# A change to a kernel

A Trainium2 kernel in Tile for eight cores. Each change is traced through the code before it is run; then its result is given, and at the end why.

## The inputs

From the reference program:

~~~python
D_MODEL = 1024
BATCH = 1
SEQ = 2048
DEPTH = 1
D_MIX = D_MODEL
HEAD_DIM = 64
N_Q_HEADS = 8
N_KV_HEADS = 2
Q_PER_KV = N_Q_HEADS // N_KV_HEADS
D_ATTN = N_Q_HEADS * HEAD_DIM
D_CONV = D_MIX - D_ATTN
CONV_WIDTH = 31
WINDOW = 128
BLOCK = 128
N_BUCKETS = 32
MAX_EXACT = N_BUCKETS // 2
MAX_DISTANCE = 128
D_FF = int(math.ceil(8 * D_MODEL / 3 / 256) * 256)
EPS = 1e-6
D_Q = N_Q_HEADS * HEAD_DIM
D_KV = N_KV_HEADS * HEAD_DIM
D_IN = D_Q + 2 * D_KV + 2 * D_CONV
kernel_name = "hymba_conformer_swa_sink_hybrid"
_drawn_inputs = setup_float32
def setup_float32(seed: int = 0) -> dict:
    key = jax.random.key(0)
    ks = jax.random.split(key, 20)
    f = jnp.float32
    nrm = lambda k, shp, sc: jax.random.normal(k, shp, f) * sc
    gain = lambda k, n: 1.0 + 0.05 * jax.random.normal(k, (n,), f)
    return {
        "x": jax.random.normal(ks[0], (BATCH, SEQ, D_MODEL), f),
        "mix_pre_g": gain(ks[1], D_MODEL),
        "mix_post_g": gain(ks[2], D_MODEL),
        "ffn_pre_g": gain(ks[3], D_MODEL),
        "ffn_post_g": gain(ks[4], D_MODEL),
        "w_in": nrm(ks[5], (D_MODEL, D_IN), D_MODEL ** -0.5),
        "conv_dw": nrm(ks[6], (CONV_WIDTH, D_CONV), CONV_WIDTH ** -0.5),
        "conv_dw_b": nrm(ks[7], (D_CONV,), 0.02),
        "conv_ln_g": gain(ks[8], D_CONV),
        "conv_ln_b": nrm(ks[9], (D_CONV,), 0.02),
        "w_conv_pw": nrm(ks[10], (D_CONV, D_CONV), D_CONV ** -0.5),
        "attn_sinks": nrm(ks[11], (N_Q_HEADS,), 0.5),
        "rel_bias": nrm(ks[12], (N_BUCKETS, N_Q_HEADS), 0.5),
        "w_out": nrm(ks[13], (D_MIX, D_MODEL), D_MIX ** -0.5),
        "w_gate": nrm(ks[14], (D_MODEL, D_FF), D_MODEL ** -0.5),
        "w_up": nrm(ks[15], (D_MODEL, D_FF), D_MODEL ** -0.5),
        "w_down": nrm(ks[16], (D_FF, D_MODEL), D_FF ** -0.5),
    }
def setup_float32(seed=0):
    import zlib
    import numpy as np
    out = dict(_drawn_inputs(seed))
    spreads = {}
    factors = {'conv_ln_b': 3.676, 'attn_sinks': 8.0}
    for name, (base, spread) in spreads.items():
        noise = np.random.default_rng([zlib.crc32(name.encode()), seed]).standard_normal(out[name].shape)
        drawn = base * np.exp(spread * noise) if base else spread * noise
        out[name] = __import__('jax').numpy.asarray(drawn.astype(out[name].dtype))
    for name, factor in factors.items():
        out[name] = (out[name] * factor).astype(out[name].dtype)
    return out
def setup_inputs():
    return {k: jnp.asarray(v).astype(jnp.bfloat16) for k, v in setup_float32(0).items()}
~~~

## The kernel

This version passes the check below.

~~~python
import math
import ml_dtypes
import numpy as np
import concourse.bass as bass
from concourse import mybir
from concourse.libnrt import PhysicalAddress, get_dma_mask_from_physical, logical_to_physical_core_id
BF = mybir.dt.bfloat16
F32 = mybir.dt.float32
ACTF = mybir.ActivationFunctionType
ALU = mybir.AluOpType
AX = mybir.AxisListType
ET = mybir.EngineType
P = 128
D = 1024
DFF = 2816
NJ = DFF // P
FA = 1920
EPS = 1e-6
NEG = -1e30
def input_shard_spec():
    return {}
def _bucket(d):
    if d < 16:
        return d
    v = 16 + int(math.log(d / 16) / math.log(128 / 16) * 16)
    return min(v, 31)
def _consts():
    bf = ml_dtypes.bfloat16
    c = np.zeros((P, 352), np.float32)
    c[:, 0:128] = np.eye(P)
    c[:, 128:256] = np.eye(P)[::-1]
    for p in range(P):
        c[p, 256 + p % 32] = 1.0
    for j in range(4):
        for m in range(8):
            c[4 * m + j, 288 + j * 8 + m] = 0.5
    e = np.zeros((33, 384), np.float32)
    for i in range(384):
        d = 255 - i
        if 0 <= d < 128:
            e[_bucket(d), i] = 1.0
        else:
            e[32, i] = 1.0
    f = np.zeros((8, P, 2), np.float32)
    f[1:, :, 0] = 1.0
    f[0, :, 1] = NEG
    return c.astype(bf), e.astype(bf), f
def kernel(tc, ins, outs):
    nc = tc.nc
    with nc.allow_non_contiguous_dma(reason="small parameter vectors"):
        with (
            tc.tile_pool(name="sb", bufs=1) as sb,
            tc.tile_pool(name="wk", bufs=2) as wk,
            tc.tile_pool(name="psum", bufs=1, space=bass.MemoryType.PSUM) as pp,
        ):
            _body(tc, nc, ins, outs[0], sb, wk, pp)
def _body(tc, nc, ins, out, sb, wk, pp):
    x = ins["x"]
    cst_np, e_np, f_np = _consts()
    cst_d = nc.inline_tensor(cst_np, name="cst_d")
    e_d = nc.inline_tensor(e_np, name="e_d")
    f_d = nc.inline_tensor(f_np, name="f_d")
    r_d = nc.dram_tensor("rline", (8, 384), BF)
    pid = nc.sync.partition_id()
    pe, ve, ac, po = nc.tensor, nc.vector, nc.scalar, nc.gpsimd
    def ps(shape, tag, dt=F32):
        return pp.tile(shape, dt, name="ps_" + tag, tag=tag, bufs={"A": 2, "B": 2, "S": 2, "T": 1, "C": 1}[tag])
    def tl(shape, name, dt=BF, tag=None):
        return sb.tile(shape, dt, name=name, tag=tag or name, bufs=1)
    win = tl([P, 8, 1792], "win", tag="big")
    wg = tl([P, 8, FA], "wg", tag="wgt")
    wu = tl([P, 8, FA], "wu")
    ar1 = tl([P, 8192], "ar1", tag="arena1")
    ar2 = tl([P, 8192], "ar2", tag="arena2")
    wo = tl([P, 8, D], "wo", tag="arena3")
    prob = ar1[:, 0:4096].rearrange("p (b h k) -> p b h k", b=2, h=8)
    hb1 = ar1[:, 4096:6144].rearrange("p (h k) -> p h k", h=8)
    hb0 = ar1[:, 6144:7168].rearrange("p (h k) -> p h k", h=8)
    xh = ar1[:, 7168:8192]
    wd = ar2[:, 0:4096].rearrange("p (m c) -> p m c", c=32)
    xT = ar2[:, 4096:7168].rearrange("p (c t) -> p c t", c=8)
    sq = ar2[:, 7168:8192].rearrange("p (c t) -> p c t", c=4)
    cst = tl([P, 352], "cst")
    ident, anti = cst[:, 0:128], cst[:, 128:256]
    xo = tl([P, 2, D], "xo")
    hnT = tl([P, 8, 256], "hnT")
    gpost = tl([P, 2, D], "gpost")
    gpre = tl([P, 2, 8], "gpre")
    nhalf = tl([P, 4], "nhalf", F32)
    wpw = tl([P, 4, 512], "wpw")
    ew = tl([33, 384], "ew")
    rba = tl([33, 8], "rba")
    dwn = tl([32, 512], "dwn")
    flg = tl([P, 2], "flg", F32)
    cvec = tl([P, 3, 4], "cvec")
    snk = tl([P, 8], "snk")
    rsb = tl([8, 384], "rsb")
    win_d = ins["w_in"].rearrange("(p c) n -> p c n", c=8)
    wg_d = ins["w_gate"].rearrange("(p c) n -> p c n", c=8)
    wu_d = ins["w_up"].rearrange("(p c) n -> p c n", c=8)
    order = tc.manual_schedule(engines={ET.PE, ET.SP, ET.DVE, ET.Activation, ET.Pool})
    order.__enter__()
    ac.dma_start(out=rba[0:32, :], in_=ins["rel_bias"][:, :])
    ac.dma_start(out=ew[:], in_=e_d[:, :])
    ac.dma_start(out=cst[:], in_=cst_d[:, :])
    ac.dma_start(out=gpre[:, 0, :], in_=ins["mix_pre_g"].rearrange("(p c) -> p c", c=8))
    nc.sync.dma_start(out=xo[:, 0, :], in_=x[0, bass.ds(pid * 256, 128), :])
    nc.sync.dma_start(out=xo[:, 1, :], in_=x[0, bass.ds(pid * 256 + 128, 128), :])
    nc.sync.dma_start(out=xh, in_=x[0, bass.ds((pid * 256 + 1920) % 2048, 128), :])
    nc.sync.dma_start(out=win[:, :, 512:768], in_=win_d[:, :, 512:768])
    zer = tl([P, 512], "zer")
    ve.memset(zer[:], 0.0)
    ve.memset(dwn[:], 0.0)
    ve.memset(rba[32:33, :], NEG)
    ve.memset(nhalf[:], -0.5)
    po.dma_start(out=dwn[1:32, :], in_=ins["conv_dw"][:, :])
    def warm(n, tag="B"):
        wps = ps([P, 512], tag)
        for _ in range(n):
            pe.matmul(wps[:], lhsT=zer[:, 0:128], rhs=zer[:], start=True, stop=True)
    warm(5)
    rps = ps([8, 384], "C")
    pe.matmul(rps[:], lhsT=rba[:], rhs=ew[:], start=True, stop=True)
    ve.tensor_copy(rsb[:], rps[:])
    nc.sync.dma_start(out=r_d[:, :], in_=rsb[:])
    nc.sync.dma_start(out=flg[:], in_=f_d[bass.ds(pid, 1), :, :].rearrange("a p f -> (a p) f"))
    nc.sync.dma_start(out=win[:, :, 0:512], in_=win_d[:, :, 0:512])
    nc.sync.dma_start(out=hb1, in_=bass.AP(r_d, 0, [[1, P], [384, 8], [1, 256]]))
    for lo in (0, 256):
        for base in (1280, 768):
            nc.sync.dma_start(
                out=win[:, :, base + lo : base + lo + 256], in_=win_d[:, :, base + lo : base + lo + 256]
            )
    po.dma_start(out=snk[:], in_=ins["attn_sinks"][:].unsqueeze(0).to_broadcast([P, 8]))
    for i, n in enumerate(["conv_dw_b", "conv_ln_g", "conv_ln_b"]):
        po.dma_start(out=cvec[:, i, :], in_=ins[n].rearrange("(c p) -> p c", p=P))
    po.dma_start(out=gpre[:, 1, :], in_=ins["ffn_pre_g"].rearrange("(p c) -> p c", c=8))
    nc.sync.dma_start(out=wo[0:64, 0:4, :], in_=ins["w_out"][0:256, :].rearrange("(g p) n -> p g n", p=64))
    nc.sync.dma_start(out=wo[64:128, 0:4, :], in_=ins["w_out"][256:512, :].rearrange("(g p) n -> p g n", p=64))
    nc.sync.dma_start(out=wpw[:], in_=ins["w_conv_pw"].rearrange("(c p) n -> p c n", p=P))
    nc.sync.dma_start(out=wo[:, 4:8, :], in_=ins["w_out"][512:1024, :].rearrange("(c p) n -> p c n", p=P))
    nc.sync.dma_start(out=gpost[:, 0, :], in_=ins["mix_post_g"][:].unsqueeze(0).to_broadcast([P, D]))
    for a, b in ((0, 640), (640, 1280), (1280, 1920)):
        nc.sync.dma_start(out=wg[:, :, a:b], in_=wg_d[:, :, a:b])
        nc.sync.dma_start(out=wu[:, :, a:b], in_=wu_d[:, :, a:b])
    nc.sync.dma_start(out=gpost[:, 1, :], in_=ins["ffn_post_g"][:].unsqueeze(0).to_broadcast([P, D]))
    warm(2)
    wsp = ps([P, 16, 8], "C")
    for g in range(16):
        for j in range(4):
            pe.matmul(
                wsp[32 * j : 32 * j + 32, g, :],
                lhsT=dwn[:, 32 * g : 32 * g + 32],
                rhs=cst[0:32, 288 + 8 * j : 296 + 8 * j],
                start=True, stop=True,
            )
    wsc = tl([P, 128], "wsc")
    gpf = tl([P, 2, 8], "gpf", F32)
    cv = tl([P, 3, 4], "cv", F32)
    nsnk = tl([P, 8], "nsnk", F32)
    def wd_part(c):
        ve.tensor_tensor(
            wd[:, 32 * c : 32 * c + 32, :],
            wsc[:, 32 * c : 32 * c + 32].unsqueeze(2).to_broadcast([P, 32, 32]),
            cst[:, 256:288].unsqueeze(1).to_broadcast([P, 32, 32]),
            ALU.mult,
        )
    def transpose8(xn, tags):
        tp = [ps([P, n, P], tag, BF) for n, tag in zip((5, 3), tags)]
        xnv = xn[:].rearrange("t (p c) -> t c p", c=8)
        for c in range(8):
            pe.transpose(tp[c // 5][:, c % 5, :], xnv[:, c, :], ident)
        return tp
    def scale_evac(dst, tp, gi):
        ve.tensor_tensor(
            dst[:, 0:5, :], tp[0][:], gpre[:, gi, 0:5].unsqueeze(2).to_broadcast([P, 5, P]), ALU.mult
        )
        for c in range(5, 8):
            ac.activation(dst[:, c, :], tp[1][:, c - 5, :], ACTF.Copy, scale=gpf[:, gi, c : c + 1])
    ssx = tl([P, 4], "ssx", F32)
    rsx = tl([P, 4], "rsx", F32)
    xsrc = [xh, xo[:, 0, :], xo[:, 1, :]]
    xns, tps = {}, {}
    def x_stat(t):
        c = slice(t, t + 1)
        junk = wk.tile([P, D], BF, name="junk", bufs=1)
        ac.activation(junk[:], xsrc[t], ACTF.Square, accum_out=ssx[:, c])
        ve.tensor_scalar(ssx[:, c], ssx[:, c], 1.0 / D, EPS, ALU.mult, ALU.add)
        po.tensor_tensor(rsx[:, c], ssx[:, c], nhalf[:, 0:1], ALU.pow)
    def x_scale(t):
        xns[t] = wk.tile([P, D], BF, name="xn")
        if t == 0:
            ve.tensor_scalar(xns[t][:], xsrc[t], rsx[:, 0:1], flg[:, 0:1], ALU.mult, ALU.mult)
        else:
            ve.tensor_scalar(xns[t][:], xsrc[t], rsx[:, t : t + 1], None, ALU.mult)
    def x_evac(t):
        scale_evac(xT[:, :, t * P : (t + 1) * P], tps[t], 0)
    x_stat(1)
    warm(8)
    x_scale(1)
    tps[1] = transpose8(xns[1], "SS")
    x_stat(2)
    ve.tensor_copy(gpf[:, 0, :], gpre[:, 0, :])
    x_scale(2)
    tps[2] = transpose8(xns[2], "AB")
    x_stat(0)
    x_evac(1)
    x_scale(0)
    tps[0] = transpose8(xns[0], "AB")
    ac.copy(wsc[:], wsp[:].rearrange("p a b -> p (a b)"))
    x_evac(2)
    x_evac(0)
    po.tensor_scalar(nsnk[:], snk[:], -1.0, None, ALU.mult)
    po.tensor_copy(cv[:], cvec[:])
    po.tensor_copy(gpf[:, 1, :], gpre[:, 1, :])
    qT = tl([P, 4, 256], "qT")
    kT = tl([P, 384], "kT")
    v = tl([P, 3, P], "v")
    vp = ps([P, 3, P], "B")
    def v_tile(t):
        for c in range(8):
            pe.matmul(
                vp[:, t, :], lhsT=xT[:, c, t * P : (t + 1) * P], rhs=win[:, c, 640:768], start=c == 0, stop=c == 7
            )
    v_tile(1)
    v_tile(2)
    kp = ps([P, 384], "B")
    for c in range(8):
        pe.matmul(kp[:], lhsT=win[:, c, 512:640], rhs=xT[:, c, :], start=c == 0, stop=c == 7)
    v_tile(0)
    ac.copy(kT[:], kp[:])
    ac.copy(v[:], vp[:])
    wd_part(0)
    for gp in range(2):
        qp = ps([P, 2, 256], "A")
        for gi in range(2):
            g = gp * 2 + gi
            for c in range(8):
                for a in range(2):
                    pe.matmul(
                        qp[64 * a : 64 * a + 64, gi, :],
                        lhsT=win[:, c, a * 256 + g * 64 : a * 256 + g * 64 + 64],
                        rhs=xT[:, c, 128:384], start=c == 0, stop=c == 7,
                    )
        ac.mul(qT[:, gp * 2 : gp * 2 + 2, :], qp[:], 0.125)
    wd_part(1)
    ve.tensor_scalar(hb0, hb1[:, :, 0:128], flg[:, 1:2], None, ALU.add)
    wd_part(2)
    wd_part(3)
    mx = tl([P, 2, 8], "mx", F32)
    nm = tl([P, 2, 8], "nm", F32)
    sm = tl([P, 2, 8], "sm", F32)
    es = tl([P, 2, 8], "es", F32)
    rd = tl([P, 2, 8], "rd", F32)
    y = tl([P, 4, 256], "y")
    mixT = tl([P, 8, 256], "mixT")
    spd = {}
    def s_mm(b, gp, tags="SS"):
        sps = spd[b, gp] = [ps([P, 2, 256], tag) for tag in tags]
        for a in range(2):
            h0 = a * 4 + gp * 2
            if b == 0:
                pe.matmul(sps[a][:, :, 0:128], lhsT=anti, rhs=hb0[:, h0 : h0 + 2, :],
                          start=True, stop=False, skip_group_check=True)
                pe.matmul(sps[a][:, :, 128:256], lhsT=anti, rhs=hb1[:, h0 : h0 + 2, 128:256],
                          start=False, stop=False, skip_group_check=True)
            else:
                pe.matmul(sps[a][:], lhsT=anti, rhs=hb1[:, h0 : h0 + 2, :],
                          start=True, stop=False, skip_group_check=True)
        for gi in range(2):
            for a in range(2):
                pe.matmul(
                    sps[a][:, gi, :],
                    lhsT=qT[64 * a : 64 * a + 64, gp * 2 + gi, b * P : (b + 1) * P],
                    rhs=kT[64 * a : 64 * a + 64, b * P : b * P + 256],
                    start=False, stop=gi == 1, skip_group_check=True,
                )
        for a in range(2):
            hs = slice(a * 4 + gp * 2, a * 4 + gp * 2 + 2)
            ve.tensor_reduce(mx[:, b, hs], sps[a][:], AX.X, ALU.max)
            ve.scalar_tensor_tensor(nm[:, b, hs], mx[:, b, hs], -1.0, nsnk[:, hs], ALU.mult, ALU.min)
    def s_exp(b, gp, a):
        for gi in range(2):
            h = a * 4 + gp * 2 + gi
            ac.activation(
                prob[:, b, h, :], spd[b, gp][a][:, gi, :], ACTF.Exp,
                bias=nm[:, b, h : h + 1], accum_out=sm[:, b, h : h + 1],
            )
    def norm_sum(b):
        ve.tensor_tensor(es[:, b, :], nm[:, b, :], nsnk[:], ALU.subtract)
        ac.activation(es[:, b, :], es[:, b, :], ACTF.Exp)
        ve.tensor_tensor(sm[:, b, :], sm[:, b, :], es[:, b, :], ALU.add)
        ve.reciprocal(rd[:, b, :], sm[:, b, :])
    def norm_p(b, hs):
        for h in hs:
            eng = po if h >= 4 else ve
            eng.tensor_scalar(prob[:, b, h, :], prob[:, b, h, :], rd[:, b, h : h + 1], None, ALU.mult)
    shs, yps, glus = {}, {}, {}
    def glu(c):
        ap_ = ps([P, 288], "A")
        gp_ = ps([P, 288], "B")
        for k in range(8):
            pe.matmul(gp_[:], lhsT=win[:, k, 1280 + c * P : 1408 + c * P], rhs=xT[:, k, 96:384], start=k == 0, stop=k == 7)
        for k in range(8):
            pe.matmul(ap_[:], lhsT=win[:, k, 768 + c * P : 896 + c * P], rhs=xT[:, k, 96:384], start=k == 0, stop=k == 7)
        th = wk.tile([P, 288], BF, name="th")
        ac.activation(th[:], gp_[:], ACTF.Tanh, scale=0.5)
        glus[c] = th, ap_
    def glu_sh(c):
        th, ap_ = glus[c]
        hc = wk.tile([P, 288], BF, name="hc")
        ve.scalar_tensor_tensor(hc[:], th[:], 1.0, ap_[:], ALU.add, ALU.mult)
        sh = wk.tile([P, 4, 288], BF, name="sh")
        for gg in range(4):
            for j in range(4):
                idx = gg * 4 + j
                cp_ = po.tensor_copy if idx % 4 == 2 else ac.copy if idx in (9, 15) else ve.tensor_copy
                cp_(sh[32 * j : 32 * j + 32, gg, 0:285], hc[32 * gg : 32 * gg + 32, j : j + 285])
        shs[c] = sh
    def taps(c):
        sh = shs[c]
        yp = yps[c] = ps([P, 256], "C")
        for m in range(8):
            for gg in range(4):
                pe.matmul(
                    yp[32 * gg : 32 * gg + 32, :],
                    lhsT=wd[:, (4 * c + gg) * 8 + m, :],
                    rhs=sh[:, gg, 1 + 4 * m : 257 + 4 * m],
                    start=m == 0, stop=m == 7,
                )
    def taps_y(c):
        ac.activation(y[:, c, :], yps[c][:], ACTF.Identity, bias=cv[:, 0, c : c + 1])
    def taps_sq(c):
        ve.tensor_tensor(sq[:, c, :], y[:, c, :], y[:, c, :], ALU.mult)
    ptd = {}
    def trp(b, a, tag):
        tp = ps([P, 2, 4, P], tag, BF)
        for hf in range(2):
            for g in range(4):
                pe.transpose(tp[:, hf, g, :], prob[:, b, a * 4 + g, hf * P : (hf + 1) * P], ident)
        pt = ptd[b, a] = wk.tile([P, 2, 4, P], BF, name="pt")
        (ve.tensor_copy if a and not b else ac.copy)(pt[:], tp[:])
    def pv(b, tag):
        op = ps([P, 4, P], tag)
        for hf in range(2):
            for a in range(2):
                pe.matmul(
                    op[64 * a : 64 * a + 64].rearrange("p g q -> p (g q)"),
                    lhsT=v[:, b + hf, 64 * a : 64 * a + 64],
                    rhs=ptd[b, a][:, hf].rearrange("p g q -> p (g q)"),
                    start=hf == 0, stop=hf == 1,
                )
        ve.tensor_copy(mixT[:, 0:4, b * P : (b + 1) * P], op[:])
    mps = {}
    def wout_half(t, ks, ns=(0, 1)):
        if t not in mps:
            mps[t] = [ps([P, 512], "AB"[n]) for n in range(2)]
        for n in ns:
            for k in ks:
                pe.matmul(
                    mps[t][n][:], lhsT=mixT[:, k, t * P : (t + 1) * P], rhs=wo[:, k, n * 512 : (n + 1) * 512],
                    start=k == 0, stop=k == 7,
                )
    s_mm(0, 0)
    s_mm(0, 1, "TC")
    s_exp(0, 0, 0)
    glu(0)
    s_exp(0, 0, 1)
    glu_sh(0)
    s_exp(0, 1, 1)
    glu(1)
    s_exp(0, 1, 0)
    glu_sh(1)
    taps(0)
    taps_y(0)
    s_mm(1, 0)
    norm_sum(0)
    norm_p(0, range(4, 8))
    s_exp(1, 0, 0)
    glu(2)
    s_exp(1, 0, 1)
    taps_sq(0)
    glu_sh(2)
    norm_p(0, range(0, 4))
    taps(1)
    taps_y(1)
    s_mm(1, 1)
    s_exp(1, 1, 0)
    glu(3)
    s_exp(1, 1, 1)
    glu_sh(3)
    trp(0, 0, "T")
    trp(0, 1, "A")
    norm_sum(1)
    norm_p(1, range(4, 8))
    taps(2)
    taps_y(2)
    taps_sq(1)
    pv(0, "B")
    taps_sq(2)
    taps(3)
    taps_y(3)
    norm_p(1, range(0, 4))
    taps_sq(3)
    wout_half(0, range(0, 4), (0,))
    sg0 = wk.tile([P, 256], BF, name="sg")
    ac.activation(sg0[:, 0:1], nhalf[:, 0:1], ACTF.Silu)
    onec = tl([P, 1], "onec")
    ve.memset(onec[:], 1.0 / 512)
    stp = ps([P, 2, 2], "C")
    for t in range(2):
        for s, src in enumerate((y[:], sq)):
            for c in range(4):
                pe.matmul(stp[:, s, t : t + 1], lhsT=src[:, c, t * P : (t + 1) * P], rhs=onec[:], start=c == 0, stop=c == 3)
    st = tl([P, 2, 2], "st", F32)
    ve.tensor_copy(st[:], stp[:])
    var = tl([P, 2], "var", F32)
    ve.tensor_tensor(var[:], st[:, 0, :], st[:, 0, :], ALU.mult)
    ve.tensor_tensor(var[:], st[:, 1, :], var[:], ALU.subtract)
    ve.tensor_scalar(var[:], var[:], 0.0, EPS, ALU.max, ALU.add)
    ab = tl([P, 2, 2], "ab", F32)
    po.tensor_tensor(ab[:, 0, :], var[:], nhalf[:, 0:2], ALU.pow)
    ve.tensor_tensor(ab[:, 1, :], ab[:, 0, :], st[:, 0, :], ALU.mult)
    abw = tl([P, 4, P], "abw")
    ve.tensor_copy(abw[:], ab[:].rearrange("p a b -> p (a b)").unsqueeze(2).to_broadcast([P, 4, P]))
    abs_ = tl([P, 2, 256], "abs_")
    def ln_silu(t):
        ts = slice(t * P, (t + 1) * P)
        ve.tensor_tensor(y[:, :, ts], y[:, :, ts], abs_[:, 0, ts].unsqueeze(1).to_broadcast([P, 4, P]), ALU.mult)
        ve.tensor_tensor(y[:, :, ts], y[:, :, ts], abs_[:, 1, ts].unsqueeze(1).to_broadcast([P, 4, P]), ALU.subtract)
        for c in range(4):
            ac.activation(y[:, c, ts], y[:, c, ts], ACTF.Silu, bias=cv[:, 2, c : c + 1], scale=cv[:, 1, c : c + 1])
    def pointwise(t):
        ts = slice(t * P, (t + 1) * P)
        cp = ps([P, 4, P], "S")
        for k in range(4):
            for m in range(4):
                pe.matmul(
                    cp[:, m, :], lhsT=wpw[:, k, m * P : (m + 1) * P], rhs=y[:, k, ts],
                    start=k == 0 and m == 0, stop=k == 3, skip_group_check=True,
                )
        ve.tensor_copy(mixT[:, 4:8, ts], cp[:])
    sst, rst = {}, {}
    def mid_a(t):
        mp = mps[t]
        ss = sst[t] = wk.tile([P, 6], F32, name="ss")
        rs = rst[t] = wk.tile([P, 2], F32, name="rs")
        for n in range(2):
            junk = wk.tile([P, D], BF, name="junk", bufs=1)
            ac.activation(junk[:, 0:512], mp[n][:], ACTF.Square, accum_out=ss[:, n : n + 1])
        ve.tensor_tensor(ss[:, 2:3], ss[:, 0:1], ss[:, 1:2], ALU.add)
        ve.tensor_scalar(ss[:, 2:3], ss[:, 2:3], 1.0 / D, EPS, ALU.mult, ALU.add)
        po.tensor_tensor(rs[:, 0:1], ss[:, 2:3], nhalf[:, 0:1], ALU.pow)
    def mid_b(t, n):
        mp, ss, rs = mps[t], sst[t], rst[t]
        ns = slice(n * 512, (n + 1) * 512)
        tmp = wk.tile([P, 512], BF, name="tmp")
        ve.scalar_tensor_tensor(tmp[:], mp[n][:], rs[:, 0:1], gpost[:, 0, ns], ALU.mult, ALU.mult)
        ve.tensor_tensor(xo[:, t, ns], tmp[:], xo[:, t, ns], ALU.add)
        junk = wk.tile([P, D], BF, name="junk", bufs=1)
        ac.activation(junk[:, 0:512], xo[:, t, ns], ACTF.Square, accum_out=ss[:, 3 + n : 4 + n])
    def mid_c(t):
        ss, rs = sst[t], rst[t]
        ve.tensor_tensor(ss[:, 5:6], ss[:, 3:4], ss[:, 4:5], ALU.add)
        ve.tensor_scalar(ss[:, 5:6], ss[:, 5:6], 1.0 / D, EPS, ALU.mult, ALU.add)
        po.tensor_tensor(rs[:, 1:2], ss[:, 5:6], nhalf[:, 0:1], ALU.pow)
    def mid_d(t):
        xns[t] = wk.tile([P, D], BF, name="xn")
        ve.tensor_scalar(xns[t][:], xo[:, t, :], rst[t][:, 1:2], None, ALU.mult)
    def mid_tr(t):
        scale_evac(hnT[:, :, t * P : (t + 1) * P], transpose8(xns[t], "TC"), 1)
    trp(1, 0, "T")
    trp(1, 1, "S")
    abp = ps([P, 2, 256], "C")
    for s in range(2):
        for t in range(2):
            pe.matmul(abp[:, s, t * P : (t + 1) * P], lhsT=abw[:, s * 2 + t, :], rhs=ident, start=True, stop=True)
    ve.tensor_copy(abs_[:], abp[:])
    ln_silu(0)
    pv(1, "S")
    ln_silu(1)
    wout_half(0, range(0, 4), (1,))
    pointwise(0)
    wout_half(1, range(0, 4), (0,))
    wout_half(0, range(4, 8))
    mid_a(0)
    pointwise(1)
    wout_half(1, range(0, 4), (1,))
    wout_half(1, range(4, 8))
    mid_b(0, 0)
    mid_b(0, 1)
    mid_c(0)
    mid_a(1)
    mid_d(0)
    warm(9, "S")
    wgub = tl([P, 8, 1792], "wgub", tag="big")
    for a, b in ((FA, 2432), (2432, DFF)):
        nc.sync.dma_start(out=wgub[:, :, a - FA : b - FA], in_=wg_d[:, :, a:b])
        nc.sync.dma_start(out=wgub[:, :, 896 + a - FA : 896 + b - FA], in_=wu_d[:, :, a:b])
    wdn_d = ins["w_down"].rearrange("(j p) n -> p j n", p=P)
    wdn = [tl([P, 8192], "wdn%d" % i, tag="arena%d" % (i + 1)) for i in range(3)]
    for i in range(3):
        n = 8 if i < 2 else 6
        nc.sync.dma_start(
            out=wdn[i][:, 0 : n * D].rearrange("p (j d) -> p j d", d=D), in_=wdn_d[:, 8 * i : 8 * i + n, :]
        )
    ff = tl([P, NJ, 256], "ff")
    def gate_up(j, t0, n, tag):
        if j * P < FA:
            wgs, wus = wg[:, :, j * P : (j + 1) * P], wu[:, :, j * P : (j + 1) * P]
        else:
            o = j * P - FA
            wgs, wus = wgub[:, :, o : o + P], wgub[:, :, 896 + o : 896 + o + P]
        gu = ps([P, 2, n], tag)
        for i, w in enumerate((wgs, wus)):
            for k in range(8):
                pe.matmul(gu[:, i, :], lhsT=w[:, k, :], rhs=hnT[:, k, t0 : t0 + n], start=k == 0, stop=k == 7)
        sg = wk.tile([P, 256], BF, name="sg")
        ac.activation(sg[:, 0:n], gu[:, 0, :], ACTF.Silu)
        ve.tensor_tensor(ff[:, j, t0 : t0 + n], sg[:, 0:n], gu[:, 1, :], ALU.mult)
    NS = 7
    mid_tr(0)
    warm(3, "S")
    mid_b(1, 0)
    mid_b(1, 1)
    after = {0: mid_c, 1: mid_d, 4: mid_tr}
    for j in range(NS):
        gate_up(j, 0, P, "SSCSSSA"[j])
        if j in after:
            after[j](1)
    for j in range(NS):
        gate_up(j, P, P, "SAB"[j % 3])
    for j in range(NS, NJ):
        gate_up(j, 0, 256, "SAB"[j % 3])
    recv_t = tl([P, 8, FA], "recv", tag="wgt")
    recv_f = recv_t[:].rearrange("p a b -> p (a b)")
    recv_a = recv_f[:, 0 : 7 * D].rearrange("p (r d) -> p r d", r=7)
    recv_b = recv_f[:, 7 * D : 14 * D].rearrange("p (r u d) -> p r u d", r=7, u=2)
    for r in range(7):
        ve.memset(recv_f[:, r * 2 * D : (r + 1) * 2 * D], 0.0)
    fin = tl([P, 2, D], "fin")
    xob = tl([P, 2, 512], "xob")
    gpb = tl([P, 512], "gpb")
    for n in range(2):
        hp = slice(64 * n, 64 * n + 64)
        nc.sync.dma_start(
            out=gpb[hp, :], in_=ins["ffn_post_g"][n * 512 : (n + 1) * 512].unsqueeze(0).to_broadcast([64, 512])
        )
        for u in range(2):
            nc.sync.dma_start(out=xob[hp, u, :], in_=xo[64 * u : 64 * u + 64, 1, n * 512 : (n + 1) * 512])
    pairs = tl([P, P], "pairs", F32)
    for a in range(2):
        for b in range(2):
            po.tensor_copy(pairs[64 * a : 64 * a + 64, 64 * b : 64 * b + 64], ident[64 * a : 64 * a + 64, 64 * a : 64 * a + 64])
    order.__exit__(None, None, None)
    def wdn_rhs(j, n):
        return wdn[j // 8][:, (j % 8) * D + n * 512 : (j % 8) * D + (n + 1) * 512]
    def down_a():
        dp = [ps([P, 512], "AB"[n]) for n in range(2)]
        for n in range(2):
            for j in range(NJ):
                pe.matmul(dp[n][:], lhsT=ff[:, j, 0:P], rhs=wdn_rhs(j, n), start=j == 0, stop=j == NJ - 1)
        ss = wk.tile([P, 6], F32, name="ss")
        rs = wk.tile([P, 2], F32, name="rs")
        for n in range(2):
            junk = wk.tile([P, D], BF, name="junk", bufs=1)
            ac.activation(junk[:, 0:512], dp[n][:], ACTF.Square, accum_out=ss[:, n : n + 1])
        ve.tensor_tensor(ss[:, 2:3], ss[:, 0:1], ss[:, 1:2], ALU.add)
        ve.tensor_scalar(ss[:, 2:3], ss[:, 2:3], 1.0 / D, EPS, ALU.mult, ALU.add)
        po.tensor_tensor(rs[:, 0:1], ss[:, 2:3], nhalf[:, 0:1], ALU.pow)
        for n in range(2):
            ns = slice(n * 512, (n + 1) * 512)
            tmp = wk.tile([P, 512], BF, name="tmp")
            ve.scalar_tensor_tensor(tmp[:], dp[n][:], rs[:, 0:1], gpost[:, 1, ns], ALU.mult, ALU.mult)
            ve.tensor_tensor(fin[:, 0, ns], tmp[:], xo[:, 0, ns], ALU.add)
    dps = [None, None]
    def down_b_mm(u, js):
        if js[0] == 0:
            dps[u] = ps([P, 512], "S")
        t0 = P + 64 * u
        for j in js:
            for n in range(2):
                pe.matmul(
                    dps[u][64 * n : 64 * n + 64, :], lhsT=ff[:, j, t0 : t0 + 64], rhs=wdn_rhs(j, n),
                    start=j == 0, stop=j == NJ - 1,
                )
    def down_b(u):
        dp = dps[u]
        ss = wk.tile([P, 6], F32, name="ss")
        rs = wk.tile([P, 2], F32, name="rs")
        junk = wk.tile([P, D], BF, name="junk", bufs=1)
        ac.activation(junk[:, 0:512], dp[:], ACTF.Square, accum_out=ss[:, 0:1])
        tmp = wk.tile([P, 512], BF, name="tmp")
        ve.tensor_tensor(tmp[:], dp[:], gpb[:], ALU.mult)
        sp_ = ps([P, 1], "C")
        pe.matmul(sp_[:], lhsT=pairs[:], rhs=ss[:, 0:1], start=True, stop=True)
        ve.tensor_scalar(ss[:, 2:3], sp_[:], 1.0 / D, EPS, ALU.mult, ALU.add)
        po.tensor_tensor(rs[:, 0:1], ss[:, 2:3], nhalf[:, 0:1], ALU.pow)
        ve.scalar_tensor_tensor(
            fin[:, 1, u * 512 : (u + 1) * 512], tmp[:], rs[:, 0:1], xob[:, u, :], ALU.mult, ALU.add
        )
    def gather(cc, i, dst, src):
        for arm in tc.SwitchCoreId([ET.Pool], n=128):
            rank = arm.logical % 8
            root = logical_to_physical_core_id(arm.logical - rank, arm.node_id_4, trn_type="TRN2")
            if rank == 0:
                total = 0
                for r in range(1, 8):
                    peer = logical_to_physical_core_id(arm.logical + r, arm.node_id_4, trn_type="TRN2")
                    total += get_dma_mask_from_physical(peer, root).bit_count()
                if i == 0:
                    cc.wait_entry_barrier(synchronizes=[recv_a, recv_b])
                cc.wait_inc(cc.sems[i], total, acquire=[dst(slice(0, 7))])
            else:
                pa = PhysicalAddress.from_phys(root, node_id=arm.node_id_4)
                cc.remote_dma(
                    dst(rank - 1), src, remote_sem=cc.sems[i], pid=pa.pnc, routing_id=pa.rid,
                    dma_engine_mask=get_dma_mask_from_physical(arm.pa.phys, root),
                )
    with (
        tc.manual_schedule(engines={ET.PE, ET.SP, ET.DVE, ET.Activation}),
        tc.collective(replica_groups=[list(range(8))], shared_outs=[recv_a, recv_b], sems=3) as cc,
    ):
        down_a()
        gather(cc, 0, lambda r: recv_a[:, r, :], fin[:, 0, :])
        nc.sync.dma_start(out=out[0, 0:P, :], in_=fin[:, 0, :])
        nc.sync.dma_start(
            out=out[0, 256:2048, :].rearrange("(r i p) d -> p r i d", i=2, p=P)[:, :, 0, :], in_=recv_a
        )
        down_b_mm(0, range(NJ))
        down_b_mm(1, range(0, 6))
        for u in range(2):
            if u:
                down_b_mm(1, range(6, NJ))
            down_b(u)
            us = slice(u * 512, (u + 1) * 512)
            gather(cc, 1 + u, lambda r: recv_b[:, r, u, :], fin[:, 1, us])
            for n in range(2):
                hp = slice(64 * n, 64 * n + 64)
                ns = slice(n * 512, (n + 1) * 512)
                eng = nc.scalar if n and u else nc.sync
                eng.dma_start(out=out[0, P + 64 * u : P + 64 * u + 64, ns], in_=fin[hp, 1, us])
                eng.dma_start(
                    out=out[0, 256:2048, ns].rearrange("(r i p) d -> p r i d", i=4, p=64)[:, :, 2 + u, :],
                    in_=recv_b[hp, :, u, :],
                )
~~~

## The check

Each version is built for the chip and then run in the instruction-level simulator with its race detector on. The run must end, and the outputs must be finite and agree with the reference within bounds. A version can fail by a data race, a semaphore race, a deadlock, NaN or inf, wrong values, a read of memory that it has not written, or a refusal by the build. The simulator fills memory that was never written with NaN and refuses most reads of bytes that still belong to an earlier tile. Tile gives a tile its slot at its first write; tiles of one tag take their slots in the order in which the code first writes them, while other ready work may be reordered; a deadlock over slots is found when the kernel is built.

## Change 1, to the kernel above

~~~diff
--- before.py
+++ after.py
@@ -114,6 +114,12 @@
     ve.memset(rba[32:33, :], NEG)
     ve.memset(nhalf[:], -0.5)
     po.dma_start(out=dwn[1:32, :], in_=ins["conv_dw"][:, :])
+    def rstd(dst, s0, s1=None):
+        if s1 is None:
+            po.tensor_scalar(dst, s0, D * EPS, -0.5, ALU.add, ALU.pow)
+        else:
+            po.tensor_scalar(s0, s0, D * EPS, None, ALU.add)
+            po.tensor_scalar(dst, s1, s0, -0.5, ALU.add, ALU.pow)
     def warm(n, tag="B"):
         wps = ps([P, 512], tag)
         for _ in range(n):
@@ -182,11 +188,17 @@
     xsrc = [xh, xo[:, 0, :], xo[:, 1, :]]
     xns, tps = {}, {}
     def x_stat(t):
-        c = slice(t, t + 1)
         junk = wk.tile([P, D], BF, name="junk", bufs=1)
-        ac.activation(junk[:], xsrc[t], ACTF.Square, accum_out=ssx[:, c])
-        ve.tensor_scalar(ssx[:, c], ssx[:, c], 1.0 / D, EPS, ALU.mult, ALU.add)
-        po.tensor_tensor(rsx[:, c], ssx[:, c], nhalf[:, 0:1], ALU.pow)
+        if t == 1:
+            ac.activation(junk[:, 0:576], xsrc[t][:, 0:576], ACTF.Square, accum_out=ssx[:, 1:2])
+            jk2 = wk.tile([P, 512], BF, name="tmp")
+            ve.scalar_tensor_tensor(
+                jk2[:, 0:448], xsrc[t][:, 576:D], 1.0, xsrc[t][:, 576:D], ALU.mult, ALU.mult, accum_out=ssx[:, 3:4]
+            )
+            rstd(rsx[:, 1:2], ssx[:, 1:2], ssx[:, 3:4])
+        else:
+            ac.activation(junk[:], xsrc[t], ACTF.Square, accum_out=ssx[:, t : t + 1])
+            rstd(rsx[:, t : t + 1], ssx[:, t : t + 1])
     def x_scale(t):
         xns[t] = wk.tile([P, D], BF, name="xn")
         if t == 0:
@@ -196,11 +208,12 @@
     def x_evac(t):
         scale_evac(xT[:, :, t * P : (t + 1) * P], tps[t], 0)
     x_stat(1)
-    warm(8)
+    ve.tensor_scalar(gpre[:, 0, :], gpre[:, 0, :], 32.0, None, ALU.mult)
+    ve.tensor_copy(gpf[:, 0, :], gpre[:, 0, :])
+    warm(4)
     x_scale(1)
     tps[1] = transpose8(xns[1], "SS")
     x_stat(2)
-    ve.tensor_copy(gpf[:, 0, :], gpre[:, 0, :])
     x_scale(2)
     tps[2] = transpose8(xns[2], "AB")
     x_stat(0)
@@ -212,6 +225,7 @@
     x_evac(0)
     po.tensor_scalar(nsnk[:], snk[:], -1.0, None, ALU.mult)
     po.tensor_copy(cv[:], cvec[:])
+    po.tensor_scalar(gpre[:, 1, :], gpre[:, 1, :], 32.0, None, ALU.mult)
     po.tensor_copy(gpf[:, 1, :], gpre[:, 1, :])
     qT = tl([P, 4, 256], "qT")
     kT = tl([P, 384], "kT")
@@ -386,10 +400,10 @@
     taps_y(1)
     s_mm(1, 1)
     s_exp(1, 1, 0)
+    trp(0, 0, "T")
     glu(3)
     s_exp(1, 1, 1)
     glu_sh(3)
-    trp(0, 0, "T")
     trp(0, 1, "A")
     norm_sum(1)
     norm_p(1, range(4, 8))
@@ -402,6 +416,7 @@
     taps_y(3)
     norm_p(1, range(0, 4))
     taps_sq(3)
+    ve.tensor_scalar(gpost[:, 0, :], gpost[:, 0, :], 32.0, None, ALU.mult)
     wout_half(0, range(0, 4), (0,))
     sg0 = wk.tile([P, 256], BF, name="sg")
     ac.activation(sg0[:, 0:1], nhalf[:, 0:1], ACTF.Silu)
@@ -412,20 +427,23 @@
         for s, src in enumerate((y[:], sq)):
             for c in range(4):
                 pe.matmul(stp[:, s, t : t + 1], lhsT=src[:, c, t * P : (t + 1) * P], rhs=onec[:], start=c == 0, stop=c == 3)
-    st = tl([P, 2, 2], "st", F32)
-    ve.tensor_copy(st[:], stp[:])
+    msq = tl([P, 2], "msq", F32)
     var = tl([P, 2], "var", F32)
-    ve.tensor_tensor(var[:], st[:, 0, :], st[:, 0, :], ALU.mult)
-    ve.tensor_tensor(var[:], st[:, 1, :], var[:], ALU.subtract)
-    ve.tensor_scalar(var[:], var[:], 0.0, EPS, ALU.max, ALU.add)
-    ab = tl([P, 2, 2], "ab", F32)
-    po.tensor_tensor(ab[:, 0, :], var[:], nhalf[:, 0:2], ALU.pow)
-    ve.tensor_tensor(ab[:, 1, :], ab[:, 0, :], st[:, 0, :], ALU.mult)
+    st = tl([P, 2], "st", F32)
+    ve.tensor_copy(st[:], stp[:, 0, :])
+    ve.tensor_tensor(msq[:], st[:], st[:], ALU.mult)
+    ve.tensor_tensor(var[:], stp[:, 1, :], msq[:], ALU.subtract)
+    ab = tl([P, 2], "ab", F32)
+    po.tensor_scalar(var[:], var[:], 0.0, EPS, ALU.max, ALU.add)
+    po.tensor_tensor(ab[:], var[:], nhalf[:, 0:2], ALU.pow)
     abw = tl([P, 4, P], "abw")
-    ve.tensor_copy(abw[:], ab[:].rearrange("p a b -> p (a b)").unsqueeze(2).to_broadcast([P, 4, P]))
+    abb = ab[:].unsqueeze(2).to_broadcast([P, 2, P])
+    ve.tensor_copy(abw[:, 0:2, :], abb)
+    ve.tensor_tensor(abw[:, 2:4, :], abb, st[:].unsqueeze(2).to_broadcast([P, 2, P]), ALU.mult)
     abs_ = tl([P, 2, 256], "abs_")
     def ln_silu(t):
         ts = slice(t * P, (t + 1) * P)
+        ve.tensor_copy(abs_[:, :, ts], abp[:, :, ts])
         ve.tensor_tensor(y[:, :, ts], y[:, :, ts], abs_[:, 0, ts].unsqueeze(1).to_broadcast([P, 4, P]), ALU.mult)
         ve.tensor_tensor(y[:, :, ts], y[:, :, ts], abs_[:, 1, ts].unsqueeze(1).to_broadcast([P, 4, P]), ALU.subtract)
         for c in range(4):
@@ -441,29 +459,25 @@
                 )
         ve.tensor_copy(mixT[:, 4:8, ts], cp[:])
     sst, rst = {}, {}
+    mgd = {}
     def mid_a(t):
         mp = mps[t]
         ss = sst[t] = wk.tile([P, 6], F32, name="ss")
         rs = rst[t] = wk.tile([P, 2], F32, name="rs")
+        mg = mgd[t] = wk.tile([P, 2, 512], BF, name="mg", bufs=1)
         for n in range(2):
             junk = wk.tile([P, D], BF, name="junk", bufs=1)
             ac.activation(junk[:, 0:512], mp[n][:], ACTF.Square, accum_out=ss[:, n : n + 1])
-        ve.tensor_tensor(ss[:, 2:3], ss[:, 0:1], ss[:, 1:2], ALU.add)
-        ve.tensor_scalar(ss[:, 2:3], ss[:, 2:3], 1.0 / D, EPS, ALU.mult, ALU.add)
-        po.tensor_tensor(rs[:, 0:1], ss[:, 2:3], nhalf[:, 0:1], ALU.pow)
+            ve.tensor_tensor(mg[:, n, :], mp[n][:], gpost[:, 0, n * 512 : (n + 1) * 512], ALU.mult)
+        rstd(rs[:, 0:1], ss[:, 0:1], ss[:, 1:2])
     def mid_b(t, n):
-        mp, ss, rs = mps[t], sst[t], rst[t]
+        ss, rs = sst[t], rst[t]
         ns = slice(n * 512, (n + 1) * 512)
-        tmp = wk.tile([P, 512], BF, name="tmp")
-        ve.scalar_tensor_tensor(tmp[:], mp[n][:], rs[:, 0:1], gpost[:, 0, ns], ALU.mult, ALU.mult)
-        ve.tensor_tensor(xo[:, t, ns], tmp[:], xo[:, t, ns], ALU.add)
+        ve.scalar_tensor_tensor(xo[:, t, ns], mgd[t][:, n, :], rs[:, 0:1], xo[:, t, ns], ALU.mult, ALU.add)
         junk = wk.tile([P, D], BF, name="junk", bufs=1)
         ac.activation(junk[:, 0:512], xo[:, t, ns], ACTF.Square, accum_out=ss[:, 3 + n : 4 + n])
     def mid_c(t):
-        ss, rs = sst[t], rst[t]
-        ve.tensor_tensor(ss[:, 5:6], ss[:, 3:4], ss[:, 4:5], ALU.add)
-        ve.tensor_scalar(ss[:, 5:6], ss[:, 5:6], 1.0 / D, EPS, ALU.mult, ALU.add)
-        po.tensor_tensor(rs[:, 1:2], ss[:, 5:6], nhalf[:, 0:1], ALU.pow)
+        rstd(rst[t][:, 1:2], sst[t][:, 3:4], sst[t][:, 4:5])
     def mid_d(t):
         xns[t] = wk.tile([P, D], BF, name="xn")
         ve.tensor_scalar(xns[t][:], xo[:, t, :], rst[t][:, 1:2], None, ALU.mult)
@@ -475,7 +489,6 @@
     for s in range(2):
         for t in range(2):
             pe.matmul(abp[:, s, t * P : (t + 1) * P], lhsT=abw[:, s * 2 + t, :], rhs=ident, start=True, stop=True)
-    ve.tensor_copy(abs_[:], abp[:])
     ln_silu(0)
     pv(1, "S")
     ln_silu(1)
@@ -490,8 +503,8 @@
     mid_b(0, 0)
     mid_b(0, 1)
     mid_c(0)
+    mid_d(0)
     mid_a(1)
-    mid_d(0)
     warm(9, "S")
     wgub = tl([P, 8, 1792], "wgub", tag="big")
     for a, b in ((FA, 2432), (2432, DFF)):
@@ -535,26 +548,31 @@
     recv_t = tl([P, 8, FA], "recv", tag="wgt")
     recv_f = recv_t[:].rearrange("p a b -> p (a b)")
     recv_a = recv_f[:, 0 : 7 * D].rearrange("p (r d) -> p r d", r=7)
-    recv_b = recv_f[:, 7 * D : 14 * D].rearrange("p (r u d) -> p r u d", r=7, u=2)
+    recv_b = recv_f[:, 7 * D : 14 * D].rearrange("p (r d) -> p r d", r=7)
     for r in range(7):
         ve.memset(recv_f[:, r * 2 * D : (r + 1) * 2 * D], 0.0)
     fin = tl([P, 2, D], "fin")
-    xob = tl([P, 2, 512], "xob")
-    gpb = tl([P, 512], "gpb")
-    for n in range(2):
-        hp = slice(64 * n, 64 * n + 64)
-        nc.sync.dma_start(
-            out=gpb[hp, :], in_=ins["ffn_post_g"][n * 512 : (n + 1) * 512].unsqueeze(0).to_broadcast([64, 512])
-        )
-        for u in range(2):
-            nc.sync.dma_start(out=xob[hp, u, :], in_=xo[64 * u : 64 * u + 64, 1, n * 512 : (n + 1) * 512])
-    pairs = tl([P, P], "pairs", F32)
-    for a in range(2):
-        for b in range(2):
-            po.tensor_copy(pairs[64 * a : 64 * a + 64, 64 * b : 64 * b + 64], ident[64 * a : 64 * a + 64, 64 * a : 64 * a + 64])
+    units = [(0, 64, 0), (64, 32, 512), (96, 32, 768)]
+    xob = tl([P, D], "xob")
+    gpb = {64: tl([P, 512], "gpb64"), 32: tl([P, 256], "gpb32")}
+    psum_mask = {64: tl([P, P], "mask64", F32), 32: tl([P, P], "mask32", F32)}
+    for m in (64, 32):
+        w = 8 * m
+        for q in range(P // m):
+            qp = slice(m * q, m * q + m)
+            nc.sync.dma_start(
+                out=gpb[m][qp, :], in_=ins["ffn_post_g"][q * w : (q + 1) * w].unsqueeze(0).to_broadcast([m, w])
+            )
+            for t0, mm, off in units:
+                if mm == m:
+                    nc.sync.dma_start(out=xob[qp, off : off + w], in_=xo[t0 : t0 + m, 1, q * w : (q + 1) * w])
+            for q2 in range(P // m):
+                po.tensor_copy(psum_mask[m][qp, m * q2 : m * q2 + m], ident[qp, qp])
+        po.tensor_scalar(gpb[m][:], gpb[m][:], 32.0, None, ALU.mult)
+    po.tensor_scalar(gpost[:, 1, :], gpost[:, 1, :], 32.0, None, ALU.mult)
     order.__exit__(None, None, None)
-    def wdn_rhs(j, n):
-        return wdn[j // 8][:, (j % 8) * D + n * 512 : (j % 8) * D + (n + 1) * 512]
+    def wdn_rhs(j, n, w=512):
+        return wdn[j // 8][:, (j % 8) * D + n * w : (j % 8) * D + (n + 1) * w]
     def down_a():
         dp = [ps([P, 512], "AB"[n]) for n in range(2)]
         for n in range(2):
@@ -565,39 +583,39 @@
         for n in range(2):
             junk = wk.tile([P, D], BF, name="junk", bufs=1)
             ac.activation(junk[:, 0:512], dp[n][:], ACTF.Square, accum_out=ss[:, n : n + 1])
-        ve.tensor_tensor(ss[:, 2:3], ss[:, 0:1], ss[:, 1:2], ALU.add)
-        ve.tensor_scalar(ss[:, 2:3], ss[:, 2:3], 1.0 / D, EPS, ALU.mult, ALU.add)
-        po.tensor_tensor(rs[:, 0:1], ss[:, 2:3], nhalf[:, 0:1], ALU.pow)
+        rstd(rs[:, 0:1], ss[:, 0:1], ss[:, 1:2])
         for n in range(2):
             ns = slice(n * 512, (n + 1) * 512)
             tmp = wk.tile([P, 512], BF, name="tmp")
             ve.scalar_tensor_tensor(tmp[:], dp[n][:], rs[:, 0:1], gpost[:, 1, ns], ALU.mult, ALU.mult)
             ve.tensor_tensor(fin[:, 0, ns], tmp[:], xo[:, 0, ns], ALU.add)
-    dps = [None, None]
+    dps = {}
     def down_b_mm(u, js):
+        t0, m, off = units[u]
+        w = 8 * m
         if js[0] == 0:
-            dps[u] = ps([P, 512], "S")
-        t0 = P + 64 * u
+            dps[u] = ps([P, w], "S")
         for j in js:
-            for n in range(2):
+            for q in range(P // m):
                 pe.matmul(
-                    dps[u][64 * n : 64 * n + 64, :], lhsT=ff[:, j, t0 : t0 + 64], rhs=wdn_rhs(j, n),
+                    dps[u][m * q : m * q + m, :], lhsT=ff[:, j, P + t0 : P + t0 + m], rhs=wdn_rhs(j, q, w),
                     start=j == 0, stop=j == NJ - 1,
                 )
     def down_b(u):
+        t0, m, off = units[u]
+        w = 8 * m
         dp = dps[u]
         ss = wk.tile([P, 6], F32, name="ss")
         rs = wk.tile([P, 2], F32, name="rs")
         junk = wk.tile([P, D], BF, name="junk", bufs=1)
-        ac.activation(junk[:, 0:512], dp[:], ACTF.Square, accum_out=ss[:, 0:1])
+        ac.activation(junk[:, 0:w], dp[:], ACTF.Square, accum_out=ss[:, 0:1])
         tmp = wk.tile([P, 512], BF, name="tmp")
-        ve.tensor_tensor(tmp[:], dp[:], gpb[:], ALU.mult)
+        ve.tensor_tensor(tmp[:, 0:w], dp[:], gpb[m][:], ALU.mult)
         sp_ = ps([P, 1], "C")
-        pe.matmul(sp_[:], lhsT=pairs[:], rhs=ss[:, 0:1], start=True, stop=True)
-        ve.tensor_scalar(ss[:, 2:3], sp_[:], 1.0 / D, EPS, ALU.mult, ALU.add)
-        po.tensor_tensor(rs[:, 0:1], ss[:, 2:3], nhalf[:, 0:1], ALU.pow)
+        pe.matmul(sp_[:], lhsT=psum_mask[m][:], rhs=ss[:, 0:1], start=True, stop=True)
+        rstd(rs[:, 0:1], sp_[:])
         ve.scalar_tensor_tensor(
-            fin[:, 1, u * 512 : (u + 1) * 512], tmp[:], rs[:, 0:1], xob[:, u, :], ALU.mult, ALU.add
+            fin[:, 1, off : off + w], tmp[:, 0:w], rs[:, 0:1], xob[:, off : off + w], ALU.mult, ALU.add
         )
     def gather(cc, i, dst, src):
         for arm in tc.SwitchCoreId([ET.Pool], n=128):
@@ -619,7 +637,7 @@
                 )
     with (
         tc.manual_schedule(engines={ET.PE, ET.SP, ET.DVE, ET.Activation}),
-        tc.collective(replica_groups=[list(range(8))], shared_outs=[recv_a, recv_b], sems=3) as cc,
+        tc.collective(replica_groups=[list(range(8))], shared_outs=[recv_a, recv_b], sems=4) as cc,
     ):
         down_a()
         gather(cc, 0, lambda r: recv_a[:, r, :], fin[:, 0, :])
@@ -628,19 +646,26 @@
             out=out[0, 256:2048, :].rearrange("(r i p) d -> p r i d", i=2, p=P)[:, :, 0, :], in_=recv_a
         )
         down_b_mm(0, range(NJ))
-        down_b_mm(1, range(0, 6))
-        for u in range(2):
-            if u:
-                down_b_mm(1, range(6, NJ))
+        for u in range(3):
+            if u < 2:
+                down_b_mm(u + 1, range(0, 8))
             down_b(u)
-            us = slice(u * 512, (u + 1) * 512)
-            gather(cc, 1 + u, lambda r: recv_b[:, r, u, :], fin[:, 1, us])
-            for n in range(2):
-                hp = slice(64 * n, 64 * n + 64)
-                ns = slice(n * 512, (n + 1) * 512)
-                eng = nc.scalar if n and u else nc.sync
-                eng.dma_start(out=out[0, P + 64 * u : P + 64 * u + 64, ns], in_=fin[hp, 1, us])
+            if u < 2:
+                down_b_mm(u + 1, range(8, NJ))
+            t0, m, off = units[u]
+            w = 8 * m
+            gather(cc, 1 + u, lambda r: recv_b[:, r, off : off + w], fin[:, 1, off : off + w])
+            for q in range(P // m):
+                qp = slice(m * q, m * q + m)
+                eng = nc.scalar if u == 2 else nc.sync
                 eng.dma_start(
-                    out=out[0, 256:2048, ns].rearrange("(r i p) d -> p r i d", i=4, p=64)[:, :, 2 + u, :],
-                    in_=recv_b[hp, :, u, :],
-                )
+                    out=out[0, P + t0 : P + t0 + m, q * w : (q + 1) * w], in_=fin[qp, 1, off : off + w]
+                )
+            for q in range(P // m):
+                qp = slice(m * q, m * q + m)
+                eng = nc.scalar if u == 2 and q % 2 else nc.sync
+                eng.dma_start(
+                    out=out[0, 256:2048, q * w : (q + 1) * w]
+                    .rearrange("(r i p) d -> p r i d", p=m, i=256 // m)[:, :, (P + t0) // m, :],
+                    in_=recv_b[qp, :, off : off + w],
+                )
~~~

### Trace

1. The diff, hunk by hunk.
- New helper `rstd`: Pool `tensor_scalar`, one or two instructions, operands `dst`, `s0`, `s1`.
- `x_stat`: tile 1's sum split over ScalarE (columns 0:576) and VectorE (576:1024), using `ssx` columns 1 and 3 and the `tmp` tag.
- `gpre[:, 0]` is scaled by 32 before `gpf`; `warm(8)` becomes `warm(4)`; `gpre[:, 1]` is scaled on Pool.
- `trp(0, 0, "T")` moves ahead of `glu(3)`.
- `gpost[:, 0]` is scaled by 32; the layer-norm statistics are rewritten (`msq`, `st`, `var`, `ab`, `abw`), and `abs_` is evacuated per half inside `ln_silu`.
- `mid_a`/`mid_b`/`mid_c`: new tile `mg` with `bufs=1`, `rstd` calls; `mid_d(0)` moves before `mid_a(1)`.
- Tail: `recv_b` becomes [P, 7, 1024]; `units`, two `gpb`, two `psum_mask`; gains scaled by 32.
- `down_a` and `down_b` use `rstd`; three units in tag S; `sems=4`; output DMAs re-indexed.

2. Arithmetic of `rstd`. `(s + D*EPS) ** -0.5` equals the old `(s/D + EPS) ** -0.5` divided by sqrt(1024) = 32. Every consumer needs a gain times 32. `gpre[:, 0]` is scaled before the copy to `gpf`, so both halves of `scale_evac` see it. `gpre[:, 1]` is scaled before its `gpf` copy on the same engine. `gpost[:, 0]` is scaled before `mid_a`, `gpost[:, 1]` before `down_a`, `gpb[m]` before `down_b`. A factor of 32 is exact in bf16. The values close.

3. Operands of the two-input form. `po.tensor_scalar(s0, s0, D * EPS, None, ALU.add)` then `po.tensor_scalar(dst, s1, s0, -0.5, ALU.add, ALU.pow)`. In `x_stat(1)` these are `ssx[:, 1:2]` and `ssx[:, 3:4]`; in `mid_a`, `mid_c` and `down_a` they are columns of `ss`. All are F32 SBUF columns written by accumulator outputs earlier. Each Pool core reads its own 16 partitions. These calls close as SBUF operands.

4. Operands of the one-input form. Callers are `x_stat(0)` and `x_stat(2)`, with `ssx` in SBUF, and `down_b`. In `down_b` the lines are `sp_ = ps([P, 1], "C")`, a matmul into `sp_`, and `rstd(rs[:, 0:1], sp_[:])`. Where does `sp_` live? `ps` returns `pp.tile(...)`, and `pp` is opened with `space=bass.MemoryType.PSUM`. Which engine reads it? With `s1` None the helper issues `po.tensor_scalar(dst, s0, D * EPS, -0.5, ALU.add, ALU.pow)`, and `po` is `nc.gpsimd`. The removed code was `ve.tensor_scalar(ss[:, 2:3], sp_[:], ...)`: VectorE read PSUM and left the result in SBUF column 2, which Pool then raised to the power. The new call has lost that evacuation.
The Trainium skill's PSUM page states that GpSimd cannot touch PSUM and that any GpSimd op with a PSUM operand fails the back end's verifier. The engine is explicit, not `nc.any`, so nothing reroutes it. `down_b(0)` is traced unconditionally. This is followed to a failure: the instruction is illegal.

5. The split statistic. ScalarE covers 576 columns and VectorE 448, 1024 in all. `jk2[:, 0:448]` fits a 512-wide tile. `ssx` columns 1 and 3 are distinct from 0 and 2, so no accumulator overlaps another. It closes.

6. `trp(0, 0, "T")` earlier. It reads `prob[:, 0, 0:4]`, normalised by `norm_p(0, range(0, 4))`, which VectorE was given before `taps(1)`. Tag T's only slot last held `spd[0, 1][0]`, whose readers are `s_mm(0, 1)`'s reduction and `s_exp(0, 1, 0)`, both earlier. `pt` has two slots and this is its first tile. No cycle.

7. Layer-norm rewrite. `st` is the mean copied from `stp[:, 0, :]`; `var` subtracts `msq` (SBUF) from `stp[:, 1, :]`, so one PSUM tensor input on VectorE. Pool's operations read `var` and `nhalf`, both SBUF. `abw[:, 2:4, :]` holds ab times st, the old `ab[:, 1, :]`, so `abp` keeps its layout. `ln_silu(t)` copies `abp[:, :, ts]` before reading `abs_`; both halves are written before their reads. Closed.

8. `mg` with one slot. The order is `mid_a(0)`, `mid_b(0, 0)`, `mid_b(0, 1)`, `mid_c(0)`, `mid_d(0)`, `mid_a(1)`. The last readers of tile 0 precede tile 1's first write on VectorE, so the slot comes free. `mid_a` multiplies one PSUM tensor by SBUF `gpost`. Closed.

9. Units and slots. Unit 0: m=64, w=512, q in 0..1. Unit 1: m=32, w=256, q in 0..3, output partitions 0, 32, 64, 96. Unit 2 is the same at t0=96. `wdn_rhs(j, 3, 256)` ends at column 1024 of the j block. Tag S has two slots: `dps[2]` opens during u=1, after `down_b(0)` has issued the readers of `dps[0]`. Each 32-row group is its own quadrant, so `start` at j=0 clears no other group's bits. Closed.

10. Outputs and semaphores. For m=64 the index is (128+0)//64 = 2 of 4; for m=32 it is 192//32 = 6 and 224//32 = 7 of 8. These are the right rows. `off + w` is 512, 768, 1024, inside `recv_b`. Semaphores 0 to 3 match `sems=4`. The lambda is used within its own loop trip. Closed.

11. SBUF space, in bytes per partition. Before: big 28672, wgt 30720, wu 30720 and arenas 49152 make 139264. The other `sb` tiles bring it to 191562 (`ff` 11264, `fin`, `xo`, `hnT`, `gpost`, `mixT`, `wpw` 4096 each, and the rest). `wk` adds junk 2048, xn 4096, th and hc 2304, sh 4608, pt 4096, sg 1024, tmp 2048, ss and rs 64: 20288. The sum is 211850, against about 212992 usable (208 KiB on the SBUF page). Growth is `mg` 2048, `gpb` 512, the masks 512, and minus 8 in the statistics, 3064 in all. The new sum is 214914, roughly 1.9 KB above that figure. The page's limit is approximate, so this is a second, less certain ground, and it is also a build refusal.

12. Ranking. No slot cycle, race or value fault was found. The Pool read of PSUM in `down_b` is certain on every schedule and met when the kernel is built; the space overrun is probable and also belongs to the build. The forecast is a refusal by the build, at `rstd(rs[:, 0:1], sp_[:])` or at allocation.

Verdict before the run: the build refuses it (chance of passing: 3 in 100).

### Result

The version was refused by the build.

~~~text
AssertionError: tensor_scalar on nc.gpsimd: op0=add and op1=pow must each be one of bypass, add, subtract, mult, max, min, is_equal, is_gt, is_ge, is_le, is_lt, the Pool engine's TENSOR_SCALAR op set (neuron-cc: NCC_IXCG966 "Instruction engine check failed (Pool)"; a bit-vector op pair is a Vector-engine-only form there, NCC_IBIR766). not_equal and the bit-vector ops run on nc.vector.tensor_scalar; divide, pow, mod and abs_max on neither engine's tensor_scalar
~~~

## Trying a fix

The message names `tensor_scalar` on `nc.gpsimd` with op0=add and op1=pow; `pow` is outside Pool's printed set for that instruction. Change 1's helper `rstd` issues this pair in both branches, first from `x_stat(1)`. The kernel before it computed the power with Pool `tensor_tensor` against `nhalf`, which passed. A repair can add `D * EPS` with allowed operations, then raise to the power that way; the helper serves every caller. Step 4 of the trace found a second illegal instruction, Pool reading `sp_` in PSUM, so here VectorE first copies `sp_` into `ss[:, 2:3]`. Step 11 counts 214914 bytes against about 212992. Three new tiles can take slots whose old tiles are dead: `mg` that of `qT`, `gpb64` that of `abs_`, `mask64` that of `abw`. The other Pool `tensor_scalar` calls use only add, mult and max.

~~~diff
--- before.py
+++ after.py
@@ -117,8 +117,8 @@
     def rstd(dst, s0, s1=None):
         if s1 is None:
-            po.tensor_scalar(dst, s0, D * EPS, -0.5, ALU.add, ALU.pow)
+            po.tensor_scalar(dst, s0, D * EPS, None, ALU.add)
         else:
-            po.tensor_scalar(s0, s0, D * EPS, None, ALU.add)
-            po.tensor_scalar(dst, s1, s0, -0.5, ALU.add, ALU.pow)
+            po.tensor_scalar(dst, s1, s0, D * EPS, ALU.add, ALU.add)
+        po.tensor_tensor(dst, dst, nhalf[:, 0:1], ALU.pow)
     def warm(n, tag="B"):
         wps = ps([P, 512], tag)
@@ -465,5 +465,5 @@
         ss = sst[t] = wk.tile([P, 6], F32, name="ss")
         rs = rst[t] = wk.tile([P, 2], F32, name="rs")
-        mg = mgd[t] = wk.tile([P, 2, 512], BF, name="mg", bufs=1)
+        mg = mgd[t] = tl([P, 2, 512], "mg", tag="qT")
         for n in range(2):
             junk = wk.tile([P, D], BF, name="junk", bufs=1)
@@ -555,6 +555,6 @@
     units = [(0, 64, 0), (64, 32, 512), (96, 32, 768)]
     xob = tl([P, D], "xob")
-    gpb = {64: tl([P, 512], "gpb64"), 32: tl([P, 256], "gpb32")}
-    psum_mask = {64: tl([P, P], "mask64", F32), 32: tl([P, P], "mask32", F32)}
+    gpb = {64: tl([P, 512], "gpb64", tag="abs_"), 32: tl([P, 256], "gpb32")}
+    psum_mask = {64: tl([P, P], "mask64", F32, tag="abw"), 32: tl([P, P], "mask32", F32)}
     for m in (64, 32):
         w = 8 * m
@@ -614,5 +614,6 @@
         sp_ = ps([P, 1], "C")
         pe.matmul(sp_[:], lhsT=psum_mask[m][:], rhs=ss[:, 0:1], start=True, stop=True)
-        rstd(rs[:, 0:1], sp_[:])
+        ve.tensor_copy(ss[:, 2:3], sp_[:])
+        rstd(rs[:, 0:1], ss[:, 2:3])
         ve.scalar_tensor_tensor(
             fin[:, 1, off : off + w], tmp[:, 0:w], rs[:, 0:1], xob[:, off : off + w], ALU.mult, ALU.add
~~~

Pool's `tensor_scalar` now uses only `add`, its power is the `tensor_tensor` form that passed before, and VectorE alone reads `sp_`. Sharing slots removes 2048 + 1024 + 512 bytes, leaving 211330, below the 211850 that passed. The last readers of `qT`, `abs_` and `abw` precede the new first writes in the code, so no slot cycle arises. What remains is a fault hidden by the refusal, such as VectorE's accumulator form in `x_stat(1)`, or the tail's re-indexed transfers. Chance of passing: 77 in 100.

The patched version passed the check.

The run confirms that the four hunks together build and pass in the simulator; the patched version was not run on a chip. The patch cures the `add`/`pow` pair. Only the `tensor_scalar` calls of `rstd` are confined to `add`; the other Pool `tensor_scalar` calls also use `mult` and `max`. It gives up the one-instruction form of `rstd` and adds a VectorE copy in `down_b`; the factor of 32, the split statistic and the three units stay. No run tested the `sp_` copy or the three shared slots alone, so neither the need for them nor the 212992 limit is proven.

## Why change 1 failed

What decides the case is that the set of allowed operations belongs to the instruction on its engine, not to the engine alone: Pool's `tensor_tensor` takes `pow` and its `tensor_scalar` does not. By the message, VectorE's `tensor_scalar` does not take `pow` either, while it does take `not_equal`, which Pool's refuses. The rule is the build's own engine check. Before the change, the multiply and add by constants ran on VectorE, and Pool received only the power, as a `tensor_tensor` with `nhalf`. The same split protected `down_b`: VectorE read the PSUM sum and Pool saw only SBUF.

On a chip. The build refuses this version, so no program exists and nothing reaches a chip.

The trace in hindsight. The refusal was forecast, but by a wrong cause. Step 4 decided it, with the PSUM read in `down_b`; the message is about `pow`. Steps 3 and 4 tested where the operands live, and step 3 also core ownership, but neither tested the op pair. Step 12 is false where it places the refusal "at `rstd(rs[:, 0:1], sp_[:])` or at allocation": `x_stat(1)` issues the refused pair long before `down_b`. Step 4's PSUM fault is real by the PSUM page and absent from the patched version, but no run showed it. Step 11's overrun is not settled: the patched version takes 3584 bytes off 214914 before its only run, which leaves 211330. Steps 2 and 5 to 10 are not contradicted.

To carry over. When a change moves an op to another instruction or engine, check each op against the op set of that instruction on that engine, as well as the operand's memory: `pow` passing in Pool's `tensor_tensor` does not make it legal in `tensor_scalar`, on Pool or on VectorE.
